# A change to a kernel

A Trainium2 kernel in Tile for eight cores. Each change is traced through the code before it is run; then its result is given, and at the end why.

## The inputs

From the reference program:

~~~python
D_MODEL = 2048
BATCH = 1
SEQ = 256
DEPTH = 1
CHUNK = 64
Q_BLOCK = 128
D_MIX = D_MODEL
M_HEADS = 4
M_DV = D_MIX // 2 // M_HEADS
M_DQK = M_DV // 2
M_QK = 2 * M_HEADS * M_DQK
CONV_W = 4
A_HEADS = 4
A_DV = D_MIX // 2 // A_HEADS
A_DQK = A_DV // 2
D_FF = -(-8 * D_MODEL // (3 * 256)) * 256
RMS_EPS = 1e-6
NEG = -1e30
IN_SIZES = (M_QK, M_HEADS * M_DV, M_HEADS * M_DV, M_HEADS, M_HEADS,
            A_HEADS * 2 * A_DQK, A_HEADS * 2 * A_DQK, A_HEADS * A_DV)
N_IN = sum(IN_SIZES)
kernel_name = 'hymba_mlstm_diffattn_block'
_drawn_inputs = setup_float32
def setup_float32(seed: int = 0) -> dict:
    key = jax.random.key(0)
    ks = jax.random.split(key, 20)
    f32 = jnp.float32
    def nrm(k, shape, scale):
        return jax.random.normal(k, shape, f32) * scale
    return {
        'x': nrm(ks[0], (BATCH, SEQ, D_MODEL), 1.0),
        'norm1_w': 1.0 + nrm(ks[1], (DEPTH, D_MODEL), 0.02),
        'w_in': nrm(ks[2], (DEPTH, D_MODEL, N_IN), D_MODEL ** -0.5),
        'conv_w': nrm(ks[3], (DEPTH, CONV_W, M_QK), CONV_W ** -0.5),
        'conv_b': nrm(ks[4], (DEPTH, M_QK), 0.02),
        'i_bias': nrm(ks[5], (DEPTH, M_HEADS), 0.1),
        'f_bias': jnp.linspace(3.0, 6.0, M_HEADS, dtype=f32)[None, :] + nrm(ks[6], (DEPTH, M_HEADS), 0.1),
        'm_norm_w': 1.0 + nrm(ks[7], (DEPTH, M_HEADS, M_DV), 0.02),
        'q_norm_w': 1.0 + nrm(ks[8], (DEPTH, A_DQK), 0.02),
        'k_norm_w': 1.0 + nrm(ks[9], (DEPTH, A_DQK), 0.02),
        'lambda_q1': nrm(ks[10], (DEPTH, A_DQK), 0.1),
        'lambda_k1': nrm(ks[11], (DEPTH, A_DQK), 0.1),
        'lambda_q2': nrm(ks[12], (DEPTH, A_DQK), 0.1),
        'lambda_k2': nrm(ks[13], (DEPTH, A_DQK), 0.1),
        'a_norm_w': 1.0 + nrm(ks[14], (DEPTH, A_HEADS, A_DV), 0.02),
        'w_out': nrm(ks[15], (DEPTH, D_MIX, D_MODEL), D_MIX ** -0.5),
        'norm2_w': 1.0 + nrm(ks[16], (DEPTH, D_MODEL), 0.02),
        'w_gate': nrm(ks[17], (DEPTH, D_MODEL, D_FF), D_MODEL ** -0.5),
        'w_up': nrm(ks[18], (DEPTH, D_MODEL, D_FF), D_MODEL ** -0.5),
        'w_down': nrm(ks[19], (DEPTH, D_FF, D_MODEL), D_FF ** -0.5),
    }
def setup_float32(seed=0):
    import zlib
    import numpy as np
    out = dict(_drawn_inputs(seed))
    spreads = {}
    factors = {'conv_b': 8.0,
     'i_bias': 8.0,
     'm_norm_w': 8.0,
     'q_norm_w': 4.743,
     'k_norm_w': 4.469,
     'a_norm_w': 5.546,
     'norm2_w': 4.558}
    for name, (base, spread) in spreads.items():
        noise = np.random.default_rng([zlib.crc32(name.encode()), seed]).standard_normal(out[name].shape)
        drawn = base * np.exp(spread * noise) if base else spread * noise
        out[name] = __import__('jax').numpy.asarray(drawn.astype(out[name].dtype))
    for name, factor in factors.items():
        out[name] = (out[name] * factor).astype(out[name].dtype)
    return out
def setup_inputs():
    return {k: jnp.asarray(v).astype(jnp.bfloat16) for k, v in setup_float32(0).items()}
~~~

## The kernel

This version passes the check below.

~~~python
import math
import numpy as np
import concourse.bass as bass
from concourse import mybir
from concourse.libnrt import (
    PhysicalAddress,
    get_dma_mask_from_physical,
    logical_to_physical_core_id,
)
BF = mybir.dt.bfloat16
F32 = mybir.dt.float32
F32R = mybir.dt.float32r
AF = mybir.ActivationFunctionType
ALU = mybir.AluOpType
AX = mybir.AxisListType.X
ET = mybir.EngineType
D = 2048
KT = 16
EPS = 1e-6
NEGBIG = -1e30
LAM_INIT = 0.8 - 0.6 * math.exp(-0.3 * 0)
ALL8 = ("core_a", "core_b", "hbm")
def input_shard_spec():
    return {
        "w_out": (None, None, ALL8),
        "w_gate": (None, None, ALL8),
        "w_up": (None, None, ALL8),
        "w_down": (None, None, ALL8),
        "norm2_w": (None, ALL8),
    }
def _flags():
    t = np.zeros((8, 8), np.float32)
    for r in range(8):
        p, j = r >> 1, r & 1
        t[r, 0] = 1.0 - j
        t[r, 1] = float(j)
        t[r, 2 + p] = 1.0
    return t
def kernel(tc, ins, outs):
    nc = tc.nc
    V, A, P, G, S = nc.vector, nc.scalar, nc.tensor, nc.gpsimd, nc.sync
    pid = nc.partition_id()
    def rng(e, lo, hi):
        return e.with_bounds(min_val=lo, max_val=hi, guaranteed_mod_val=0, out_of_modulus=1)
    pp_, jj = rng(pid >> 1, 0, 3), rng(pid & 1, 0, 1)
    gg, hh = rng(pid >> 2, 0, 1), rng((pid >> 1) & 1, 0, 1)
    import contextlib
    with contextlib.ExitStack() as es:
        cp = es.enter_context(tc.sbuf_pool(name="const", bufs=1))
        wp = es.enter_context(tc.sbuf_pool(name="work", bufs=2))
        ps = es.enter_context(tc.psum_pool(name="psum", bufs=8))
        def T(shape, dt, name):
            return cp.tile(shape, dt, name=name)
        def W(shape, dt, name, bufs=2):
            return wp.tile(shape, dt, name=name, tag=name, bufs=bufs)
        def PS(name, dt=F32):
            return ps.tile([128, 512 if dt == F32 else 1024], dt, name=name, tag="ps")
        ENG = {ET.PE, ET.Activation, ET.DVE, ET.Pool, ET.SP}
        es.enter_context(tc.manual_schedule(engines=ENG))
        x_sb = cp.tile([128, 2, D], BF, name="x_sb", tag="whx")
        xv = ins["x"][0].rearrange("(b p) d -> p b d", p=128)
        wA, wC, wB = [cp.tile([128, KT, 258], BF, name=n, tag="w8", bufs=3) for n in ("wA", "wC", "wB")]
        wG8 = T([128, KT, 8], BF, "wG8")
        wo = cp.tile([128, KT, 256], BF, name="wo", tag="whw")
        wgu = T([128, KT, 2, 704], BF, "wgu")
        xo = T([128, 2, 256], BF, "xo")
        win = ins["w_in"][0].rearrange("(k p) n -> p k n", p=128)
        offA = rng(3080 + jj * 1024 + pp_ * 256, 3080, 4872)
        offB = rng(1024 + jj * 4104 + pp_ * 256, 1024, 5896)
        offW = rng(hh * 512 + gg * 256, 0, 768)
        offC = rng((1 - jj) * (2048 + pp_ * 256) + jj * offW, 0, 2816)
        onesb = T([128, 128], BF, "onesb")
        V.memset(onesb[:], 1.0)
        n1r = T([16, 128], BF, "n1r")
        qkr = T([2, 128], BF, "qkr")
        cwr = T([8, 128], BF, "cwr")
        fl = T([128, 8], F32, "fl")
        ifb = T([128, 2, 4], BF, "ifb")
        vec = T([8, 128], BF, "vec")
        n2r = T([2, 128], BF, "n2r")
        cbr = T([128, 256], BF, "cbr")
        V.memset(cbr[:], 0.0)
        flags_d = nc.inline_tensor(_flags(), "flags_tab")
        S.dma_start(out=x_sb[:, 0, 0:1024], in_=xv[:, 0, 0:1024])
        S.dma_start(out=n1r[:], in_=ins["norm1_w"][0].rearrange("(k p) -> k p", p=128))
        S.dma_start(out=x_sb[:, 0, 1024:2048], in_=xv[:, 0, 1024:2048])
        chain = []
        dmy = T([128, 1], F32, "dummy")
        A.activation(dmy[:], onesb[:, 0:1], AF.Softplus)
        chain.append(A.dma_start(out=wA[:, 0:4, 0:256], in_=win[:, 0:4, bass.ds(offA, 256)]))
        A.dma_start(out=fl[:], in_=flags_d[bass.ds(pid, 1), :].to_broadcast([128, 8]))
        A.dma_start(out=qkr[0:1, :], in_=ins["q_norm_w"][0:1, :])
        A.dma_start(out=qkr[1:2, :], in_=ins["k_norm_w"][0:1, :])
        small = [
            (vec[0:2, :], ins["m_norm_w"][0, bass.ds(pp_, 1), :].rearrange("o (u p) -> (o u) p", p=128)),
            (wG8[:], win[:, :, 3072:3080]),
            (vec[2:4, :], ins["a_norm_w"][0, bass.ds(pp_, 1), :].rearrange("o (u p) -> (o u) p", p=128)),
        ]
        wq = []
        def wdma(out, in_, n_small=0):
            wq.append((out, in_, n_small))
        def w_issue(n, after=None):
            for _ in range(min(n, len(wq))):
                out, in_, n_small = wq.pop(0)
                d = S.dma_start(out=out, in_=in_)
                deps = [chain[-4]] if len(chain) >= 6 else []
                if after is not None:
                    deps.append(after)
                    after = None
                for x in deps:
                    tc.add_manual_dep(
                        d.ins,
                        x.ins.name,
                        mybir.DependencyInfo(mybir.DependencyClass.Sync, mybir.DependencyReason.DATA),
                        reason="throttle",
                    )
                chain.append(d)
                for _ in range(n_small):
                    if small:
                        o, i = small.pop(0)
                        S.dma_start(out=o, in_=i)
        for s in range(1, 4):
            wdma(wA[:, 4 * s : 4 * s + 4, 0:256], win[:, 4 * s : 4 * s + 4, bass.ds(offA, 256)], s - 1)
        for s in range(4):
            wdma(wC[:, 4 * s : 4 * s + 4, 0:256], win[:, 4 * s : 4 * s + 4, bass.ds(offC, 256)])
        wdma(x_sb[:, 1, 0:1024], xv[:, 1, 0:1024])
        for s in range(4):
            wdma(wB[:, 4 * s : 4 * s + 4, 0:256], win[:, 4 * s : 4 * s + 4, bass.ds(offB, 256)])
        wdma(x_sb[:, 1, 1024:2048], xv[:, 1, 1024:2048])
        wdma(xo[:], xv[:, :, bass.ds(pid * 256, 256)])
        wov = ins["w_out"][0].rearrange("(k p) n -> p k n", p=128)
        for s in range(4):
            wdma(wo[:, 4 * s : 4 * s + 4, :], wov[:, 4 * s : 4 * s + 4, :])
        gv = ins["w_gate"][0].rearrange("(k p) n -> p k n", p=128)
        uv = ins["w_up"][0].rearrange("(k p) n -> p k n", p=128)
        for i, v in enumerate((gv, uv)):
            for s in range(0, 16, 4):
                wdma(wgu[:, s : s + 4, i, 0:256], v[:, s : s + 4, 0:256])
        for s in range(0, 16, 2):
            for i, v in enumerate((gv, uv)):
                wdma(wgu[:, s : s + 2, i, 256:704], v[:, s : s + 2, 256:704])
        dv = ins["w_down"][0]
        wd = [cp.tile([128, 8, 2, 258], BF, name=f"wd{c}", tag="w8", bufs=3) for c in range(3)]
        for c in range(3):
            for r in range(0, 8, 4):
                for t in range(2):
                    q0 = (2 * c + t) * 128
                    dq = dv.rearrange("(r q) c -> q r c", r=8)
                    if (c, t) == (2, 1):
                        h = r // 4
                        wdma(wd[c][64 * h : 64 * h + 64, 0:4, t, 0:256], dq[q0 : q0 + 64, h:8:2, :])
                    else:
                        n = 2 if (c, t, r) == (0, 1, 4) else 4
                        for r_ in range(r, r + 4, n):
                            wdma(wd[c][:, r_ : r_ + n, t, 0:256], dq[q0 : q0 + 128, r_ : r_ + n, :])
        w_issue(8)
        id32 = T([128, 128], F32, "id32")
        G.memset(id32[:], 0.0)
        G.affine_select(out=id32[:], in_=id32[:], compare_op=ALU.not_equal, fill=1.0, base=0,
                        pattern=[[-1, 128]], channel_multiplier=1)
        idb = T([128, 128], BF, "idb")
        G.tensor_copy(idb[:], id32[:])
        ones32 = T([128, 128], F32, "ones32")
        tri32 = T([128, 128], F32, "tri32")
        zero32 = T([128, 256], F32, "zero32")
        trim = T([128, 128], F32, "trim")
        mrow = T([128, 2, 128], BF, "mrow")
        for u in range(2):
            G.dma_start(out=cwr[4 * u : 4 * u + 4, :], in_=ins["conv_w"][0, :, bass.ds(offW + u * 128, 128)])
        junk = cp.tile([128, D], BF, name="junk", tag="junk", bufs=1)
        vc1 = T([128, 16], F32, "vc1")
        qkc = T([128, 2], F32, "qkc")
        vcb = T([128, 8], F32, "vcb")
        wcol = T([128, 1], F32, "wcol")
        vc = T([128, 8], F32, "vc")
        g2 = T([128, 2], F32, "g2")
        dg = T([128, 8, 128], BF, "dg")
        selm, sela, oh = fl[:, 0:1], fl[:, 1:2], fl[:, 2:6]
        xT = [cp.tile([128, KT, 128], BF, name=f"xT{b}", tag=f"wht{b}") for b in range(2)]
        r1 = T([128, 2], F32, "r1")
        epsr = T([128, 2], F32, "epsr")
        r1b = [T([128, 128], F32, f"r1b{b}") for b in range(2)]
        ct = T([128, 2, 3 + 256], BF, "ct")
        sAll = T([128, 2, 2, 128], F32R, "sAll")
        sA = [sAll[:, b, :, :] for b in range(2)]
        rA = [T([128, 2, 128], F32R, f"rA{b}") for b in range(2)]
        sC = [T([128, 2, 128], BF, f"sC{b}") for b in range(2)]
        rC = [T([128, 2, 128], BF, f"rC{b}") for b in range(2)]
        vt = T([128, 2, 256], BF, "vt")
        acol = T([128, 2], F32, "acol")
        Mb = T([128, 2, 128], F32, "Mb")
        em = T([128, 2], F32, "em")
        Et = [T([128, b + 1, 128], F32, f"Et{b}") for b in range(2)]
        wgT = [T([128, 2, 128], F32, f"wgT{b}") for b in range(2)]
        mixT = [T([128, 2, 128], BF, f"mixT{b}") for b in range(2)]
        mixall = [T([128, 8, 2, 128], BF, f"mixall{b}") for b in range(2)]
        x1m = [T([128, 129], F32, f"x1m{b}") for b in range(2)]
        x1all = [T([128, 8, 129], F32, f"x1all{b}") for b in range(2)]
        x1v = [t[:].rearrange("p r f -> p (r f)").bitcast(BF).rearrange("p (r f) -> p r f", r=8) for t in x1all]
        x1r = [T([128, 256], BF, f"x1r{b}") for b in range(2)]
        r2h = [T([128, 1], F32, f"r2h{b}") for b in range(2)]
        r2b = [T([128, 128], F32, f"r2b{b}") for b in range(2)]
        hm = [[T([128, 2, 128], BF, f"hm{b}_{c}") for c in range(3)] for b in range(2)]
        hall = [[T([128, 8, 2, 128], BF, f"hall{b}_{c}") for c in range(3)] for b in range(2)]
        om = [T([128, n], BF, f"om{i}") for i, n in enumerate((256, 128, 128))]
        oall = [T([128, 8, n], BF, f"oall{i}") for i, n in enumerate((256, 128))]
        ofin = T([128, 4, 258], BF, "ofin")
        for t in oall + [ofin]:
            V.memset(t[:].rearrange("p r c -> p (r c)").bitcast(F32), 0.0)
        shared = [t[:] for lst in (rA, rC, mixall, x1all, oall, [ofin]) for t in lst]
        shared += [t[:] for l2 in hall for t in l2]
        cc = es.enter_context(
            tc.collective(replica_groups=[list(range(8))], shared_outs=shared, sems=13)
        )
        sems = list(cc.sems)
        G.dma_start(out=ifb[:, 0, :], in_=ins["i_bias"][0:1, :].to_broadcast([128, 4]))
        G.dma_start(out=ifb[:, 1, :], in_=ins["f_bias"][0:1, :].to_broadcast([128, 4]))
        G.dma_start(out=cbr[0:1, :], in_=ins["conv_b"][0:1, bass.ds(offW, 256)])
        zrow = T([128, 128], BF, "zrow")
        V.memset(zrow[:], 0.0)
        mhalf = T([128, 2], F32, "mhalf")
        V.memset(mhalf[:], -0.5)
        V.memset(ones32[:], 1.0)
        onesr = T([128, 128], F32R, "onesr")
        V.tensor_copy(onesr[:], ones32[:])
        def lam_loads():
            for i, nm in enumerate(("lambda_q1", "lambda_k1", "lambda_q2", "lambda_k2")):
                G.dma_start(out=vec[4 + i : 5 + i, :], in_=ins[nm][0:1, :])
        def late_loads():
            G.affine_select(out=tri32[:], in_=ones32[:], compare_op=ALU.is_ge, fill=0.0, base=0,
                            pattern=[[1, 128]], channel_multiplier=-1)
            G.affine_select(out=trim[:], in_=zero32[:, 0:128], compare_op=ALU.is_ge, fill=-NEGBIG, base=0,
                            pattern=[[1, 128]], channel_multiplier=-1)
        def n2_load():
            G.dma_start(out=n2r[:], in_=ins["norm2_w"][0].rearrange("(k p) -> k p", p=128))
        def rsqrt(out, v, eps, n=1):
            t = W([128, n], F32, f"rs_t{n}")
            V.tensor_scalar(t[:], v, eps, None, ALU.add)
            G.tensor_tensor(out=out, in0=t[:], in1=mhalf[:, 0:n], op=ALU.pow)
        def ag(dst, src, pat="R p f -> S p R f"):
            sem = sems.pop(0)
            inc = cc.remote_dma_broadcast_einops(dst, src, remote_sem=sem, repeat=pat)
            cc.wait_inc(sem, inc, acquire=[dst])
        def send_A(b):
            sem = sems.pop(0)
            for arm in tc.SwitchCoreId([ET.Pool]):
                pd = logical_to_physical_core_id(arm.logical ^ 1, arm.node_id_4, trn_type="TRN2")
                mask = get_dma_mask_from_physical(arm.pa.phys, pd)
                assert bin(mask).count("1") == 16
                cc.remote_dma(rA[b][:], sA[b],
                              remote_sem=sem,
                              pid=PhysicalAddress.from_phys(pd).pnc, routing_id=arm.pa.rid, dma_engine_mask=mask)
            cc.wait_inc(sem, 16, acquire=[rA[b][:]])
        def send_C(b):
            sem = sems.pop(0)
            for arm in tc.SwitchCoreId([ET.Pool]):
                lg = arm.logical
                base, i = lg - lg % 4, lg % 4
                for u in range(2):
                    dst = base + 2 * u + (0 if i & 1 else 1)
                    pd = logical_to_physical_core_id(dst, arm.node_id_4, trn_type="TRN2")
                    mask = get_dma_mask_from_physical(arm.pa.phys, pd)
                    assert bin(mask).count("1") == 16
                    cc.remote_dma(rC[b][:, i >> 1, :], sC[b][:, u, :], remote_sem=sem,
                                  pid=PhysicalAddress.from_phys(pd).pnc, routing_id=arm.pa.rid,
                                  dma_engine_mask=mask)
            cc.wait_inc(sem, 32, acquire=[rC[b][:]])
        def warm(n):
            p_ = PS("warm")
            for _ in range(n):
                P.matmul(p_[:, 0:128], onesb[:], onesb[:], start=True, stop=True)
        def n1_cols():
            p_ = PS("pn1", BF)
            P.transpose(p_[:, 0:16], n1r[:], idb[0:16, 0:16])
            V.tensor_copy(vc1[:], p_[:, 0:16])
            V.memset(zero32[:], 0.0)
            V.memset(mrow[:], 0.0)
            V.memset(ct[:, :, 0:3], 0.0)
            V.memset(mrow[0:1, 0, 0:64], 1.0)
            V.memset(mrow[0:1, 1, 64:128], NEGBIG)
        def proj_T(b, c, act=False, defer=False, ret=False):
            p_ = PS("pxT", BF)
            for i in range(4):
                k = 4 * c + i
                P.transpose(p_[:, i * 128 : i * 128 + 128], x_sb[:, b, k * 128 : k * 128 + 128], idb[:])
            def ev():
                for i in range(4):
                    A.activation(xT[b][:, 4 * c + i, :], p_[:, i * 128 : i * 128 + 128], AF.Copy,
                                 scale=vc1[:, 4 * c + i : 4 * c + i + 1])
            if defer:
                return ev
            if ret:
                return lambda: V.tensor_tensor(
                    out=xT[b][:, 4 * c : 4 * c + 4, :], in0=p_[:, 0:512].rearrange("p (k t) -> p k t", k=4),
                    in1=vc1[:, 4 * c : 4 * c + 4].unsqueeze(2).to_broadcast([128, 4, 128]), op=ALU.mult)
            if not act:
                V.tensor_tensor(out=xT[b][:, 4 * c : 4 * c + 4, :],
                                in0=p_[:, 0:512].rearrange("p (k t) -> p k t", k=4),
                                in1=vc1[:, 4 * c : 4 * c + 4].unsqueeze(2).to_broadcast([128, 4, 128]), op=ALU.mult)
            else:
                ev()
        ssxs = [T([128, 2], F32, f"ssx{b}") for b in range(2)]
        def x_sq(b, h):
            A.activation(junk[:, 0:1024], x_sb[:, b, h * 1024 : h * 1024 + 1024], AF.Square,
                         scale=D**-0.5, accum_out=ssxs[b][:, h : h + 1])
        def x_fin(b):
            ssx = ssxs[b]
            vx = W([128, 1], F32, "vx")
            V.tensor_tensor(out=vx[:], in0=ssx[:, 0:1], in1=ssx[:, 1:2], op=ALU.add)
            rsqrt(r1[:, b : b + 1], vx[:], EPS)
            V.tensor_scalar(epsr[:, b : b + 1], vx[:], EPS, EPS * EPS, ALU.mult, ALU.add)
        def gates_mm(b):
            pg = PS("pg")
            for k in range(KT):
                P.matmul(pg[:, 0:2], xT[b][:, k, :], wsel[:, k, :], start=(k == 0), stop=(k == KT - 1))
            return pg
        def r1_diag(b):
            d = W([128, 128], F32R, "d1")
            V.tensor_scalar(d[:], id32[:], r1[:, b : b + 1], None, ALU.mult)
            return d
        def r1_rows(b, d):
            p_ = PS("pr1")
            P.matmul(p_[:, 0:128], onesr[:], d[:], start=True, stop=True)
            A.activation(r1b[b][:], p_[:, 0:128], AF.Copy)
        gt = T([128, 2, 2], F32, "gt")
        spt = T([128, 2], F32, "spt")
        pfs = T([128, 2], F32, "pfs")
        ea = T([128, 2, 128], F32, "ea")
        def gates_a(b, pg):
            V.scalar_tensor_tensor(gt[:, b, :], pg, r1[:, b : b + 1], bif[:], ALU.mult, ALU.add)
            A.activation(spt[:, b : b + 1], gt[:, b, 1:2], AF.Softplus, scale=-1.0)
        def gates_f(b, mid=None):
            pf = PS("pf")
            P.matmul(pf[:, 0:1], tri32[:], spt[:, b : b + 1], start=True, stop=(b == 0))
            if b == 1:
                P.matmul(pf[:, 0:1], ones32[:], spt[:, 0:1], start=False, stop=True)
            if mid:
                mid()
            V.tensor_copy(pfs[:, b : b + 1], pf[:, 0:1])
            V.tensor_tensor(out=acol[:, b : b + 1], in0=gt[:, b, 0:1], in1=pf[:, 0:1], op=ALU.add)
        def gates_b(b):
            da = W([128, 128], F32R, "da")
            V.tensor_scalar(da[:], id32[:], acol[:, b : b + 1], None, ALU.mult)
            return da
        def gates_c(b, da):
            gates_c1(b, da)
            gates_c2(b)
        def gates_c1(b, da):
            pa = PS("pa")
            P.matmul(pa[:, 0:128], onesr[:], da[:], start=True, stop=True)
            V.tensor_tensor_scan(out=Mb[:, b, :], data0=zero32[:, 0:128], data1=pa[:, 0:128],
                                 initial=(NEGBIG if b == 0 else Mb[:, 0, 127:128]), op0=ALU.add, op1=ALU.max)
        def gates_c2(b):
            V.tensor_tensor(out=ea[:, b, :], in0=Mb[:, b, :], in1=trim[:], op=ALU.add)
        def gates_e(b):
            A.activation(Et[b][:, b, :], ea[:, b, :], AF.Exp, scale=-1.0, bias=acol[:, b : b + 1])
        def gates_d(b):
            mc = W([128, 1], F32, "mc")
            jk = W([128, 128], F32, "jk")
            V.scalar_tensor_tensor(jk[:], Mb[:, b, :], 1.0, id32[:], ALU.mult, ALU.mult, accum_out=mc[:])
            return mc
        def gates_m(b, mc):
            gates_m1(b, mc)
            gates_m2(b, mc)
        def gates_m1(b, mc):
            V.tensor_tensor(out=mc[:], in0=pfs[:, b : b + 1], in1=mc[:], op=ALU.subtract)
        def gates_m2(b, mc):
            V.tensor_scalar(mc[:], mc[:], 47.0, None, ALU.min)
            A.activation(em[:, b : b + 1], mc[:], AF.Exp)
            if b == 1:
                A.activation(Et[1][:, 0, :], Mb[:, 1, :], AF.Exp, scale=-1.0, bias=acol[:, 0:1])
        wsel = wA[:, :, 256:258]
        bif = T([128, 2], F32, "bif")
        cm = T([128, 1], F32, "cm")
        SC = 128 ** -0.5
        hs = T([128, 2], F32, "hs")
        epsm, epsa = T([128, 1], F32, "epsm"), T([128, 1], F32, "epsa")
        def sel_prep():
            V.tensor_scalar(epsm[:], selm, EPS, None, ALU.mult)
            V.tensor_scalar(epsa[:], sela, EPS, None, ALU.mult)
            V.tensor_scalar(hs[:, 0:1], selm, 0.5, None, ALU.mult)
            V.tensor_scalar(hs[:, 1:2], sela, 1.0 - LAM_INIT, None, ALU.mult)
            p_ = PS("pqk", BF)
            P.transpose(p_[:, 0:2], qkr[:], idb[0:2, 0:2])
            V.tensor_copy(qkc[:], p_[:, 0:2])
            sm = T([128, 2], F32, "sm")
            V.tensor_scalar(sm[:, 0:1], selm, SC, None, ALU.mult)
            V.tensor_scalar(cm[:], selm, 0.25 * SC, None, ALU.mult)
            V.tensor_scalar(sm[:, 1:2], qkc[:, 1:2], sela, None, ALU.mult)
            V.scalar_tensor_tensor(wcol[:], qkc[:, 0:1], sm[:, 0:1], sm[:, 1:2], ALU.mult, ALU.add)
        def gate_prep():
            tw = T([128, KT * 2, 4], F32, "tw")
            V.tensor_tensor(out=tw[:], in0=wG8[:].rearrange("p k (a h) -> p (k a) h", a=2),
                            in1=oh.unsqueeze(1).to_broadcast([128, KT * 2, 4]), op=ALU.mult)
            with nc.allow_low_precision(reason="one nonzero term"):
                V.tensor_reduce(out=wsel, in_=tw[:].rearrange("p (k a) h -> p k a h", a=2), axis=AX, op=ALU.add)
        def bias_prep():
            tb2 = T([128, 2, 4], F32, "tb2")
            V.tensor_tensor(out=tb2[:], in0=ifb[:], in1=oh.unsqueeze(1).to_broadcast([128, 2, 4]), op=ALU.mult)
            V.tensor_reduce(out=bif[:], in_=tb2[:], axis=AX, op=ALU.add)
        def vec_T():
            p_ = PS("pv", BF)
            P.transpose(p_[:, 0:8], vec[:], idb[0:8, 0:8])
            return p_
        def vec_C(p_):
            V.tensor_copy(vc[:], p_[:, 0:8])
        def n2_cols():
            p_ = PS("pv", BF)
            P.transpose(p_[:, 0:2], n2r[:], idb[0:2, 0:2])
            V.tensor_copy(g2[:], p_[:, 0:2])
        def conv_diag():
            p_ = PS("pcw", BF)
            P.transpose(p_[:, 0:8], cwr[:], idb[0:8, 0:8])
            V.tensor_copy(vcb[:], p_[:, 0:8])
        def conv_dg(i0, i1):
            for i in range(i0, i1):
                V.tensor_scalar(dg[:, i, :], idb[:], vcb[:, i : i + 1], None, ALU.mult)
        gcol = T([128, 2, 2], F32, "gcol")
        nlam = T([128, 1], F32, "nlam")
        def lam_lp():
            lp = T([128, 2], F32, "lp")
            V.tensor_tensor(out=lp[:], in0=vc[:, 4:8:2], in1=vc[:, 5:8:2], op=ALU.mult)
            return lp
        def lam_gcol():
            V.tensor_scalar(gcol[:, 0, :], vc[:, 0:2], hs[:, 0:1], None, ALU.mult)
            V.scalar_tensor_tensor(gcol[:, 1, :], vc[:, 2:4], hs[:, 1:2], gcol[:, 0, :], ALU.mult, ALU.add)
        def lam_b(lp):
            pl = PS("pl")
            P.matmul(pl[:, 0:2], ones32[:], lp[:], start=True, stop=True)
            le = T([128, 2], F32, "le")
            A.activation(le[:], pl[:, 0:2], AF.Exp)
            return le
        def lam_c1(le):
            V.tensor_tensor(out=nlam[:], in0=le[:, 1:2], in1=le[:, 0:1], op=ALU.subtract)
        def lam_c2():
            V.tensor_scalar(nlam[:], nlam[:], LAM_INIT, None, ALU.subtract)
        def proj(b, w, name, k0=0, k1=KT, p_=None, n=256):
            p_ = p_ or PS(name)
            for k in range(k0, k1):
                P.matmul(p_[:, 0:n], xT[b][:, k, :], w[:, k, 0:n], start=(k == 0), stop=(k == KT - 1))
            return p_
        def A_norm(b, pA, mid=None):
            ssa = W([128, 2], F32, "ssa")
            jk = W([128, 128], BF, "jka")
            for c in range(2):
                A.activation(jk[:], pA[:, c * 128 : c * 128 + 128], AF.Square, scale=128**-0.5,
                             accum_out=ssa[:, c : c + 1])
            ra = W([128, 2], F32, "ra")
            if b == 1 and mid:
                mid()
            rsqrt(ra[:], ssa[:], epsr[:, b : b + 1], 2)
            if b == 0 and mid:
                mid()
            an = W([128, 256], F32, "an")
            V.tensor_tensor(out=an[:].rearrange("p (c d) -> p c d", c=2),
                            in0=pA[:, 0:256].rearrange("p (c d) -> p c d", c=2),
                            in1=ra[:].unsqueeze(2).to_broadcast([128, 2, 128]), op=ALU.mult)
            return an
        def A_send(b, an):
            pt = PS("ptA")
            for c in range(2):
                P.transpose(pt[:, c * 128 : c * 128 + 128], an[:, c * 128 : c * 128 + 128], id32[:])
            i_ = V.tensor_scalar(sA[b], pt[:, 0:256].rearrange("p (c t) -> p c t", c=2), wcol[:], None, ALU.mult)
            send_A(b)
            return i_
        def C_proj(b, k0=0, k1=KT, p_=None):
            p_ = p_ or [PS("pC"), PS("pC")]
            for k in range(k0, k1):
                for u in range(2):
                    P.matmul(p_[u][:, 0:128], wC[:, k, u * 128 : u * 128 + 128], xT[b][:, k, :],
                             start=(k == 0), stop=(k == KT - 1))
            return p_
        def C_evac(b, p_):
            for u in range(2):
                V.tensor_tensor(out=ct[:, u, 3 + b * 128 : 131 + b * 128], in0=p_[u][:, 0:128], in1=r1b[b][:], op=ALU.mult)
        def C_conv_mm(b):
            py = PS("py")
            for u in range(2):
                o = py[:, u * 128 : u * 128 + 128]
                P.matmul(o, cbr[:, u * 128 : u * 128 + 128], onesb[:], start=True, stop=False)
                for w in range(4):
                    P.matmul(o, dg[:, 4 * u + w, :],
                             ct[:, u, b * 128 + w : b * 128 + w + 128], start=False, stop=(w == 3))
            return py
        def C_conv_act(b, py):
            th = W([128, 256], F32, "thc")
            A.activation(th[:], py[:, 0:256], AF.Tanh, scale=0.5)
            return V.scalar_tensor_tensor(sC[b][:].rearrange("p u t -> p (u t)"), th[:], 1.0, py[:, 0:256], ALU.add, ALU.mult)
        def o_gate(b):
            tg = W([128, 2, 128], BF, "tg")
            A.activation(tg[:], ct[:, :, 3 + b * 128 : 131 + b * 128], AF.Tanh, scale=0.5)
            return tg
        def o_gate_w(b, tg):
            for u in range(2):
                G.tensor_scalar(wgT[b][:, u, :], tg[:, u, :], gcol[:, 0, u : u + 1], gcol[:, 1, u : u + 1], ALU.mult, ALU.add)
        def B_evac(b, pB):
            A.activation(vt[:, b, :], pB[:, 0:256], AF.Copy, scale=r1[:, b : b + 1])
        def M_qk(b):
            K = 128 * (b + 1)
            nb = b + 1
            pS = PS("pS")
            for c in range(2):
                P.matmul(pS[:, c * K : c * K + K], rA[b][:, c, :], sAll[:, 0:nb, c, :], start=True, stop=False)
                P.matmul(pS[:, c * K + K - 128 : c * K + K], mrow[:, 0, :], mrow[:, 1, :], start=False, stop=True)
            return pS
        mx_i = [None]
        def M_max(b, pS):
            K = 128 * (b + 1)
            mx = W([128, 2], F32, "mx")
            mx_i[0] = V.tensor_reduce(out=mx[:], in_=pS[:, 0 : 2 * K].rearrange("p (c k) -> p c k", c=2), axis=AX, op=ALU.max,
                            negate=True)
            return mx
        def M_exp(b, pS, mx):
            K = 128 * (b + 1)
            e = W([128, 2, K], BF, f"e{b}", 1)
            rs_ = W([128, 2], F32, "rsum")
            for c in (1, 0):
                A.activation(e[:, c, :], pS[:, c * K : (c + 1) * K], AF.Exp, bias=mx[:, c : c + 1],
                             accum_out=rs_[:, c : c + 1])
            return e, rs_
        def M_pr(b, e, rs_, mid=None):
            K = 128 * (b + 1)
            co = W([128, 1], F32, "co")
            rc = W([128, 1], F32, "rc")
            V.reciprocal(rc[:], rs_[:, 1:2])
            V.scalar_tensor_tensor(co[:], rs_[:, 0:1], nlam[:], rc[:], ALU.mult, ALU.mult)
            if mid:
                mid()
            pr = W([128, K], BF, f"pr{b}", 1)
            V.scalar_tensor_tensor(pr[:], e[:, 1, :], co[:], e[:, 0, :], ALU.mult, ALU.add)
            return pr
        def M_rsa(b, rs_):
            rsa = W([128, 1], F32, "rsa")
            V.tensor_scalar(rsa[:], rs_[:, 0:1], epsa[:], None, ALU.mult)
            V.tensor_tensor(out=rsa[:], in0=rsa[:], in1=rs_[:, 0:1], op=ALU.mult)
            return rsa
        def M_w(b):
            K = 128 * (b + 1)
            pM = PS("pM")
            for s in range(b + 1):
                P.matmul(pM[:, s * 128 : s * 128 + 128], rC[s][:, 1, :], rC[b][:, 0, :], start=True, stop=True)
            return pM
        def M_wt(b, pM):
            K = 128 * (b + 1)
            wt = W([128, K], BF, f"wt{b}", 1)
            V.scalar_tensor_tensor(wt[:], pM[:, 0:K], cm[:], Et[b][:].rearrange("p s t -> p (s t)"), ALU.mult, ALU.mult)
            return wt
        def M_blend(b, pr, wt):
            return M_blend2(b, M_prT(b, pr), wt)
        def M_prT(b, pr):
            pP = PS("pP", BF)
            for s in range(b + 1):
                P.transpose(pP[:, s * 128 : s * 128 + 128], pr[:, s * 128 : s * 128 + 128], idb[:])
            return pP
        def M_blend2(b, pP, wt):
            K = 128 * (b + 1)
            cbm = W([128, K], BF, f"cbm{b}", 1)
            V.scalar_tensor_tensor(cbm[:], pP[:, 0:K], sela, wt[:], ALU.mult, ALU.add)
            return cbm
        def M_pv(b, cbm, rsa, mid=None, mid2=None):
            pO = PS("pO")
            pN = PS("pN")
            for s in range(b + 1):
                P.matmul(pN[:, 0:1], cbm[:, s * 128 : s * 128 + 128], onesb[:, 0:1], start=(s == 0), stop=(s == b))
                P.matmul(pO[:, 0:256], cbm[:, s * 128 : s * 128 + 128], vt[:, s, :], start=(s == 0), stop=(s == b))
            jk = W([128, 256], BF, "jkm")
            ssm = W([128, 1], F32, "ssm")
            A.activation(jk[:], pO[:, 0:256], AF.Square, scale=1.0 / 16, accum_out=ssm[:])
            if mid:
                mid()
            dn = W([128, 1], F32, "dn")
            V.scalar_tensor_tensor(dn[:], pN[:, 0:1], -1.0, em[:, b : b + 1], ALU.mult, ALU.max)
            V.tensor_tensor(out=dn[:], in0=pN[:, 0:1], in1=dn[:], op=ALU.max)
            e2 = W([128, 1], F32, "e2")
            V.scalar_tensor_tensor(e2[:], dn[:], epsm[:], dn[:], ALU.mult, ALU.mult)
            rm, rv = W([128, 1], F32, "rm"), W([128, 1], F32, "rv")
            V.scalar_tensor_tensor(rv[:], e2[:], rsa[:], ssm[:], ALU.add, ALU.add)
            G.tensor_tensor(out=rm[:], in0=rv[:], in1=mhalf[:, 0:1], op=ALU.pow)
            if mid2:
                mid2()
            y = W([128, 256], BF, "y")
            V.tensor_scalar(y[:], pO[:, 0:256], rm[:], None, ALU.mult)
            return y
        def M_send(b, y):
            pY = PS("pY", BF)
            for u in range(2):
                P.transpose(pY[:, u * 128 : u * 128 + 128], y[:, u * 128 : u * 128 + 128], idb[:])
            mix_i = V.tensor_tensor(out=mixT[b][:].rearrange("p u t -> p (u t)"), in0=pY[:, 0:256],
                            in1=wgT[b][:].rearrange("p u t -> p (u t)"), op=ALU.mult)
            ag(mixall[b][:].rearrange("p r u t -> p r (u t)"), mixT[b][:].rearrange("p u t -> p (u t)"))
            return mix_i
        def O_mm(b, u, mid=None):
            pX = PS("pX")
            P.matmul(pX[:, 0:128], xo[:, b, u * 128 : u * 128 + 128], idb[:], start=True, stop=False)
            for r in range(8):
                if r == 4 and mid:
                    mid()
                for u2 in range(2):
                    kt = (r & 1) * 8 + (r >> 1) * 2 + u2
                    P.matmul(pX[:, 0:128], wo[:, kt, u * 128 : u * 128 + 128], mixall[b][:, r, u2, :], start=False,
                             stop=(r == 7 and u2 == 1))
            return pX
        def O_evac(b, u, pX, sq):
            if u == 0:
                sq = W([128, 2, 128], BF, "sq")
            A.activation(sq[:, u, :], pX[:, 0:128], AF.Square, scale=D**-0.5)
            o = x1m[b][:, 64 * u : 64 * u + 64].bitcast(BF)
            if u == 0:
                return sq, V.tensor_scalar(o, pX[:, 0:128], g2[:, u : u + 1], None, ALU.mult)
            A.activation(o, pX[:, 0:128], AF.Copy, scale=g2[:, u : u + 1])
        def O_send(b, pXs, sq, mid=None):
            pq = PS("pq")
            for u in range(2):
                P.matmul(pq[:, 0:1], sq[:, u, :], onesb[:, 0:1], start=(u == 0), stop=(u == 1))
            x1_i = V.tensor_copy(x1m[b][:, 128:129], pq[:, 0:1])
            ag(x1all[b][:], x1m[b][:])
            x1t = W([128, 256], BF, "x1t")
            for u in range(2):
                A.activation(x1t[:, u * 128 : u * 128 + 128], pXs[u][:, 0:128], AF.Copy)
            return x1t, x1_i
        def out_proj(b, mid=None, mid0=None):
            p0 = O_mm(b, 0, mid0)
            sq, i = O_evac(b, 0, p0, None)
            if mid:
                mid(i)
            p1 = O_mm(b, 1)
            O_evac(b, 1, p1, sq)
            return [p0, p1], sq
        def half(i):
            return rng(jj * 128, 0, 128) if i == 0 else rng(128 - jj * 128, 0, 128)
        def out_res(b, x1t):
            pR = PS("pR", BF)
            for u in range(2):
                P.transpose(pR[:, u * 128 : u * 128 + 128], x1t[:, u * 128 : u * 128 + 128], idb[:])
            if b == 0:
                A.activation(x1r[b][:], pR[:, 0:256], AF.Copy)
            else:
                for i in range(2):
                    A.activation(x1r[b][:, i * 128 : i * 128 + 128], pR[:, bass.ds(half(i), 128)], AF.Copy)
        def norm2(b, mid=None, split=False):
            s2 = W([128, 1], F32, "s2")
            V.tensor_reduce(out=s2[:], in_=x1all[b][:, :, 128:129].rearrange("p r o -> p (r o)"),
                            axis=AX, op=ALU.add)
            r2 = W([128, 1], F32, "r2")
            rsqrt(r2[:], s2[:], EPS)
            if mid:
                mid()
            if split:
                return r2
            return norm2_b(b, r2)
        def norm2_b(b, r2):
            V.tensor_scalar(r2h[b][:], r2[:], 0.5, None, ALU.mult)
            d2 = W([128, 128], F32R, "d2")
            V.tensor_scalar(d2[:], id32[:], r2[:], None, ALU.mult)
            return d2
        def norm2_rows(b, d2):
            p2 = PS("p2")
            P.matmul(p2[:, 0:128], onesr[:], d2[:], start=True, stop=True)
            A.activation(r2b[b][:], p2[:, 0:128], AF.Copy)
        wl = cp.tile([128, KT, 128], BF, name="wl", tag="junk", bufs=1)
        def wl_prep():
            for i in range(2):
                V.tensor_copy(wl[:, :, 64 * i : 64 * i + 64], wgu[:, :, i, 640:704])
        def ffn_chunk(b, c, hooks=(), defer=False):
            hooks = list(hooks)
            def hook():
                if hooks:
                    h = hooks.pop(0)
                    if h:
                        h()
            pg = PS("pG")
            if c < 2:
                for i in range(2):
                    for t in range(2):
                        o = pg[:, (2 * i + t) * 128 : (2 * i + t) * 128 + 128]
                        f0 = (2 * c + t) * 128
                        for k in range(KT):
                            P.matmul(o, wgu[:, k, i, f0 : f0 + 128], x1v[b][:, k // 2, (k % 2) * 128 : (k % 2) * 128 + 128],
                                     start=(k == 0), stop=(k == KT - 1))
                        hook()
                tg = W([128, 2, 128], F32, "ftg")
                V.tensor_tensor(out=tg[:], in0=pg[:, 0:256].rearrange("p (a t) -> p a t", a=2),
                                in1=r2b[b][:].unsqueeze(1).to_broadcast([128, 2, 128]), op=ALU.mult)
                th = W([128, 2, 128], F32, "fth")
                A.activation(th[:], tg[:], AF.Tanh, scale=0.5)
                def fin():
                    V.scalar_tensor_tensor(th[:], th[:], 1.0, tg[:], ALU.add, ALU.mult)
                    V.tensor_tensor(out=hm[b][c][:], in0=th[:], in1=pg[:, 256:512].rearrange("p (a t) -> p a t", a=2),
                                    op=ALU.mult)
                    if not defer:
                        h_ag(b, c)
                return fin if defer else fin()
            else:
                for i in range(3):
                    o = pg[:, i * 128 : i * 128 + 128]
                    for k in range(KT):
                        lhsT = wgu[:, k, i, 512:640] if i < 2 else wl[:, k, :]
                        P.matmul(o, lhsT, x1v[b][:, k // 2, (k % 2) * 128 : (k % 2) * 128 + 128],
                                 start=(k == 0), stop=(k == KT - 1))
                    hook()
                c2_evac(b, pg[:, 0:128], pg[:, 128:256], pg[0:64, 256:384], pg[64:128, 256:384])
            h_ag(b, c)
        def c2_evac(b, g0, u0, g1, u1):
            ul = W([64, 128], F32, "ul")
            A.activation(ul[:], u1, AF.Copy, scale=selm[0:64, :])
            tg = W([128, 2, 128], F32, "ftg")
            V.tensor_tensor(out=tg[:, 0, :], in0=g0, in1=r2b[b][:], op=ALU.mult)
            V.tensor_tensor(out=tg[0:64, 1, :], in0=g1, in1=r2b[b][0:64, :], op=ALU.mult)
            th = W([128, 2, 128], F32, "fth")
            A.activation(th[:, 0, :], tg[:, 0, :], AF.Tanh, scale=0.5)
            A.activation(th[0:64, 1, :], tg[0:64, 1, :], AF.Tanh, scale=0.5)
            V.scalar_tensor_tensor(th[:, 0, :], th[:, 0, :], 1.0, tg[:, 0, :], ALU.add, ALU.mult)
            V.scalar_tensor_tensor(th[0:64, 1, :], th[0:64, 1, :], 1.0, tg[0:64, 1, :], ALU.add, ALU.mult)
            V.tensor_tensor(out=hm[b][2][:, 0, :], in0=th[:, 0, :], in1=u0, op=ALU.mult)
            V.tensor_tensor(out=hm[b][2][0:64, 1, :], in0=th[0:64, 1, :], in1=ul[:], op=ALU.mult)
            A.activation(th[64:128, 1, :], th[0:64, 1, :], AF.Copy)
            V.scalar_tensor_tensor(hm[b][2][64:128, 1, :], th[64:128, 1, :], sela[64:128, :], u1, ALU.mult, ALU.mult)
        def h_ag(b, c):
            if c == 0:
                hsem[b] = [sems.pop(0), 0]
            hsem[b][1] += cc.remote_dma_broadcast_einops(
                hall[b][c][:].rearrange("p r a t -> p r (a t)"), hm[b][c][:].rearrange("p a t -> p (a t)"),
                remote_sem=hsem[b][0], repeat="R p f -> S p R f")
            if c == 2:
                cc.wait_inc(hsem[b][0], hsem[b][1], acquire=[t[:] for t in hall[b]])
        hsem = {}
        def ffn_k(b, hooks, pre):
            p1, pg_, pu_ = PS("pG"), PS("pG"), PS("pG")
            P.matmul(p1[:].rearrange("p (a t) -> p a t", a=4), zrow[:],
                     onesb[:].unsqueeze(1).to_broadcast([128, 4, 128]), start=True, stop=False)
            def rhs(k):
                return x1v[b][:, k // 2, (k % 2) * 128 : (k % 2) * 128 + 128]
            for k in range(KT):
                if k in hooks:
                    hooks[k]()
                for i in range(2):
                    for t in range(2):
                        o = (2 * i + t) * 128
                        P.matmul(p1[:, o : o + 128], wgu[:, k, i, 256 + t * 128 : 384 + t * 128], rhs(k),
                                 start=False, stop=(k == KT - 1 and o == 384))
                for i, p_ in enumerate((pg_, pu_)):
                    P.matmul(p_[:, 0:128], wgu[:, k, i, 512:640], rhs(k), start=(k == 0), stop=(k == KT - 1))
            tg = W([128, 2, 128], F32, "ftg")
            th = W([128, 2, 128], F32, "fth")
            V.tensor_tensor(out=tg[:], in0=p1[:, 0:256].rearrange("p (a t) -> p a t", a=2),
                            in1=r2b[b][:].unsqueeze(1).to_broadcast([128, 2, 128]), op=ALU.mult)
            A.activation(th[:], tg[:], AF.Tanh, scale=0.5)
            V.scalar_tensor_tensor(th[:], th[:], 1.0, tg[:], ALU.add, ALU.mult)
            V.tensor_tensor(out=hm[b][1][:], in0=th[:], in1=p1[:, 256:512].rearrange("p (a t) -> p a t", a=2), op=ALU.mult)
            h_ag(b, 1)
            p3 = PS("pG")
            for k in range(KT):
                P.matmul(p3[:, 0:128], wl[:, k, :], rhs(k), start=(k == 0), stop=(k == KT - 1))
            pre()
            c2_evac(b, pg_[:, 0:128], pu_[:, 0:128], p3[0:64, 0:128], p3[64:128, 0:128])
            h_ag(b, 2)
        wh = []
        def wh_alloc():
            for i in range(2):
                wh.append([cp.tile([128, 32, 128], BF, name=f"whb{i}", tag=("whx", "whw")[i]),
                           cp.tile([128, 16, 128], BF, name=f"whs{i}", tag=f"wht{i}")])
        def wd_halves(c, t):
            n = 4 if (c, t) == (2, 1) else 8
            for i, eng in ((0, V.tensor_copy), (1, A.copy)):
                s0 = (16 * c + 8 * t) % 32
                eng(wh[i][c // 2][:, s0 : s0 + n, :], wd[c][:, 0:n, t, bass.ds(half(i), 128)])
        def down_mm(b, c, pD, cols, n):
            pD = pD or PS("pD")
            for t in range(2):
                if (c, t) == (2, 1):
                    if b not in hps:
                        hps[b] = W([128, 4, 128], BF, "hp")
                        V.tensor_tensor(out=hps[b][:], in0=hall[b][2][:, 0:8:2, 1, :], in1=hall[b][2][:, 1:8:2, 1, :], op=ALU.add)
                    for i in range(4):
                        P.matmul(pD[:, 0:n], hps[b][:, i, :], cols(2, 1, i), start=False, stop=(i == 3))
                    break
                for r in range(8):
                    P.matmul(pD[:, 0:n], hall[b][c][:, r, t, :], cols(c, t, r),
                             start=(c == 0 and t == 0 and r == 0), stop=False)
            return pD
        hps = {}
        def down_fin(b, pD, i, c0=0, c1=256):
            V.scalar_tensor_tensor(om[i][:], pD[:, 0 : c1 - c0], r2h[b][:], x1r[b][:, c0:c1], ALU.mult, ALU.add)
            o = outs[0][0, b * 128 : b * 128 + 128, :]
            if i == 2:
                A.activation(ofin[:, 0, 0:128], om[i][:], AF.Copy)
                gather(om[i], lambda r: ofin[:, r // 2, (r % 2) * 128 : (r % 2) * 128 + 128], ofin[:])
                for j in (0, 2):
                    S.dma_start(out=o.rearrange("p (j q) -> p j q", j=4)[:, j : j + 2, 128:384], in_=ofin[:, j : j + 2, 0:256])
                return
            A.activation(oall[i][:, 0, :], om[i][:], AF.Copy)
            gather(om[i], lambda r: oall[i][:, r, :], oall[i][:])
            if i == 0:
                for r in range(0, 8, 2):
                    S.dma_start(out=o.rearrange("p (r c) -> p r c", r=8)[:, r : r + 2, :], in_=oall[0][:, r : r + 2, :])
            else:
                S.dma_start(out=o.rearrange("p (j q c) -> p j q c", j=4, q=4)[:, :, 0:4:3, :],
                            in_=oall[1][:].rearrange("p (j h) c -> p j h c", h=2))
        def gather(m, slot, al):
            sem = sems.pop(0)
            total = 3 * 16 + 4 * 8
            for arm in tc.SwitchCoreId([ET.Pool]):
                r = arm.logical % 8
                if r == 0:
                    cc.wait_inc(sem, total, acquire=[al])
                else:
                    pd = logical_to_physical_core_id(arm.logical - r, arm.node_id_4, trn_type="TRN2")
                    mask = get_dma_mask_from_physical(arm.pa.phys, pd)
                    assert bin(mask).count("1") == (16 if r < 4 else 8)
                    cc.remote_dma(slot(r), m[:], remote_sem=sem,
                                  pid=PhysicalAddress.from_phys(pd).pnc, routing_id=arm.pa.rid,
                                  dma_engine_mask=mask)
        st = {}
        warm(24)
        n1_cols()
        proj_T(0, 0)
        proj_T(0, 1)
        proj_T(0, 2)
        x_sq(0, 0)
        x_sq(0, 1)
        x_fin(0)
        lam_loads()
        proj_T(0, 3)
        d10 = r1_diag(0)
        pA0 = proj(0, wA, "pA", 0, 8)
        conv_diag()
        sel_prep()
        proj(0, wA, "pA", 8, 12, pA0)
        proj(0, wA, "pA", 12, 16, pA0)
        an0 = A_norm(0, pA0, lambda: (gate_prep(), conv_dg(0, 2)))
        r1_rows(0, d10)
        late_loads()
        warm(12)
        pC0 = C_proj(0, 0, 4)
        pg0 = gates_mm(0)
        bias_prep()
        w_issue(4, A_send(0, an0))
        C_proj(0, 4, 8, pC0)
        n2_load()
        gates_a(0, pg0[:, 0:2])
        conv_dg(2, 8)
        C_proj(0, 8, 16, pC0)
        gates_f(0, lambda: C_evac(0, pC0))
        p_v = vec_T()
        tg0 = o_gate(0)
        da0 = gates_b(0)
        vec_C(p_v)
        lp = lam_lp()
        lam_gcol()
        o_gate_w(0, tg0)
        py0 = C_conv_mm(0)
        sC_i = C_conv_act(0, py0)
        send_C(0)
        w_issue(8, sC_i)
        x_sq(1, 0)
        pS0 = M_qk(0)
        mx0 = M_max(0, pS0)
        gates_c1(0, da0)
        le = lam_b(lp)
        st["T10"] = proj_T(1, 0, defer=True)
        lam_c1(le)
        gates_c2(0)
        lam_c2()
        mc0 = gates_d(0)
        pB0 = proj(0, wB, "pB", 0, 10)
        es0 = M_exp(0, pS0, mx0)
        gates_e(0)
        st["T10"]()
        pr0 = M_pr(0, *es0, lambda: gates_m1(0, mc0))
        gates_m2(0, mc0)
        pM0 = M_w(0)
        wt0 = M_wt(0, pM0)
        proj(0, wB, "pB", 10, 14, pB0)
        pP0 = M_prT(0, pr0)
        proj(0, wB, "pB", 14, 16, pB0)
        B_evac(0, pB0)
        cb0 = M_blend2(0, pP0, wt0)
        rsa0 = M_rsa(0, es0[1])
        st["T11"] = proj_T(1, 1, defer=True)
        st["T12"] = proj_T(1, 2, ret=True)
        y0 = M_pv(0, cb0, rsa0, st["T11"], st["T12"])
        pC1 = C_proj(1, 0, 4)
        pA1 = proj(1, wA, "pA", 0, 4, None, 258)
        pB1 = proj(1, wB, "pB", 0, 4)
        st["T13"] = proj_T(1, 3, defer=True)
        x_sq(1, 1)
        st["T13"]()
        C_proj(1, 4, 7, pC1)
        mix_i = M_send(0, y0)
        x_fin(1)
        w_issue(3, mix_i)
        d11 = r1_diag(1)
        proj(1, wA, "pA", 4, 16, pA1, 258)
        proj(1, wB, "pB", 4, 8, pB1)
        C_proj(1, 7, 10, pC1)
        an1 = A_norm(1, pA1)
        r1_rows(1, d11)
        n2_cols()
        gates_a(1, pA1[:, 256:258])
        C_proj(1, 10, 14, pC1)
        pX0, sq0 = out_proj(0, None, lambda: w_issue(1, A_send(1, an1)))
        C_proj(1, 14, 15, pC1)
        x1t0, x1_i = O_send(0, pX0, sq0)
        w_issue(3, x1_i)
        C_proj(1, 15, 16, pC1)
        gates_f(1, lambda: C_evac(1, pC1))
        da1 = gates_b(1)
        proj(1, wB, "pB", 8, 10, pB1)
        py1 = C_conv_mm(1)
        C_conv_act(1, py1)
        send_C(1)
        pS1 = M_qk(1)
        mx1 = M_max(1, pS1)
        w_issue(10, mx_i[0])
        gates_c1(1, da1)
        gates_c2(1)
        es1 = M_exp(1, pS1, mx1)
        gates_e(1)
        gates_m(1, gates_d(1))
        pr1 = M_pr(1, *es1)
        rsa1 = M_rsa(1, es1[1])
        proj(1, wB, "pB", 10, 16, pB1)
        B_evac(1, pB1)
        tg1 = o_gate(1)
        def h_0():
            st["r2"] = norm2(0, lambda: st.update(wt1=M_wt(1, M_w(1))), True)
            o_gate_w(1, tg1)
        def h_1():
            st["cb1"] = M_blend(1, pr1, st["wt1"])
            st["d20"] = norm2_b(0, st["r2"])
        def h_2():
            st["y1"] = M_pv(1, st["cb1"], rsa1)
        def h_3():
            norm2_rows(0, st["d20"])
            out_res(0, x1t0)
        def h_send1():
            w_issue(5, M_send(1, st["y1"]))
            st["fin00"]()
        def h_o1():
            st["o1"] = out_proj(1)
        def h_os1():
            st["x1t1"], i = O_send(1, *st["o1"])
            w_issue(100, i)
            h_ag(0, 0)
            wl_prep()
        st["fin00"] = ffn_chunk(0, 0, [h_0, h_1, h_2, h_3], defer=True)
        ffn_k(0, {2: h_send1, 10: h_o1, 12: h_os1}, lambda: st.update(d21=norm2(1)))
        out_res(1, st["x1t1"])
        ffn_chunk(1, 0, [None, lambda: norm2_rows(1, st["d21"])])
        wh_alloc()
        wd_halves(0, 0)
        ffn_chunk(1, 1)
        wd_halves(0, 1)
        ffn_chunk(1, 2)
        wd_halves(1, 0)
        wd_halves(1, 1)
        wd_halves(2, 0)
        wd_halves(2, 1)
        pD0 = None
        for c in range(3):
            pD0 = down_mm(0, c, pD0, lambda c, t, r: wd[c][:, r, t, 0:256], 256)
        down_fin(0, pD0, 0)
        for i in range(2):
            pD1 = None
            for c in range(3):
                pD1 = down_mm(1, c, pD1, lambda c, t, r: wh[i][c // 2][:, (16 * c + 8 * t) % 32 + r, :], 128)
            down_fin(1, pD1, 1 + i, i * 128, i * 128 + 128)
~~~

## The check

Each version is built for the chip and then run in the instruction-level simulator with its race detector on. The run must end, and the outputs must be finite and agree with the reference within bounds. A version can fail by a data race, a semaphore race, a deadlock, NaN or inf, wrong values, a read of memory that it has not written, or a refusal by the build. The simulator fills memory that was never written with NaN and refuses most reads of bytes that still belong to an earlier tile. Tile gives a tile its slot at its first write; tiles of one tag take their slots in the order in which the code first writes them, while other ready work may be reordered; a deadlock over slots is found when the kernel is built.

## Change 1, to the kernel above

~~~diff
--- before.py
+++ after.py
@@ -943,8 +943,8 @@
             w_issue(100, i)
             h_ag(0, 0)
             wl_prep()
-        st["fin00"] = ffn_chunk(0, 0, [h_0, h_1, h_2, h_3], defer=True)
-        ffn_k(0, {2: h_send1, 10: h_o1, 12: h_os1}, lambda: st.update(d21=norm2(1)))
+        st["fin00"] = ffn_chunk(0, 0, [None, h_0, h_1, h_2], defer=True)
+        ffn_k(0, {1: h_3, 4: h_send1, 11: h_o1, 13: h_os1}, lambda: st.update(d21=norm2(1)))
         out_res(1, st["x1t1"])
         ffn_chunk(1, 0, [None, lambda: norm2_rows(1, st["d21"])])
         wh_alloc()
~~~

### Trace

1. The diff, hunk by hunk. Line one changes the hook list of `ffn_chunk(0, 0, ...)` from `[h_0, h_1, h_2, h_3]` to `[None, h_0, h_1, h_2]`. It touches the times of `norm2(0, ...)`, `M_w(1)`, `M_blend`, `M_pv` and the PSUM tag `ps`. Line two changes the hooks of `ffn_k(0, ...)`: `h_3` is now at k=1, `h_send1` at 4 (was 2), `h_o1` at 11 (was 10), `h_os1` at 13 (was 12). It touches `r2b[0]`, `x1r[0]`, the tiles `p2` and `pR`, and the issue place of the sends. No shape or semaphore constant changes.

2. Hook times in `ffn_chunk`, run by hand. `hook()` is called once after each (i,t) group of sixteen matmuls. The (0,0) call pops `None`, and `if h:` skips it. Then (0,1) runs `h_0`, (1,0) runs `h_1` and (1,1) runs `h_2`. The list is now empty and `h_3` has not run. Before the change, the (1,1) call ran `h_3`.

3. Data between the moved hooks. `h_0` writes `st["r2"]` and `st["wt1"]`; `h_1` reads both and writes `cb1` and `d20`; `h_2` reads `cb1` and writes `y1`; `h_3` reads `d20` and `x1t0`. The relative order h_0, h_1, h_2, h_3 is kept, and `h_send1` at k=4 comes after `h_2`. The Python names all exist when used, so no lookup fails.

4. What follows the fourth hook inside `ffn_chunk`? The next lines are `V.tensor_tensor(out=tg[:], in0=pg[:, 0:256]..., in1=r2b[b][:].unsqueeze(1).to_broadcast([128, 2, 128]), op=ALU.mult)` and then the Tanh. Does `defer=True` put this off? The inner `def fin()` holds only the `scalar_tensor_tensor` on `th`, the product into `hm[b][c]` and the optional `h_ag`. The `tg` multiply stands before `def fin()` and is traced at once. With b=0 it reads all 128x128 float32 of `r2b[0]`.

5. Who writes `r2b[0]` before that read? The tile is made by `T([128, 128], F32, f"r2b{b}")`, and `tile()` writes nothing. A search for `r2b` finds one writer, `A.activation(r2b[b][:], p2[:, 0:128], AF.Copy)` in `norm2_rows`. `norm2_rows(0, ...)` is called only from `h_3`. No memset covers it: the loop of zeroing memsets runs over `oall + [ofin]` only. After the change `h_3` runs in `ffn_k` at k=1, traced after `ffn_chunk` has returned. The suspicion is therefore followed to a failure.

6. Could dependency tracking repair the order? Dependencies come from the access history in traced order. The read is traced first, so the later Copy becomes a write after a read and has to come behind it. The kernel also runs under `manual_schedule` for all five engines. The vector multiply thus meets bytes that no instruction has written, in a tile that has not even received its slot by a first write. Unwritten SBUF is NaN in the simulator, so the multiply would carry NaN into `tg`, `th` and `hm[0][0]`, but the unwritten read itself comes earlier.

7. Second reader of `r2b[0]`: in `ffn_k` the `tg` multiply and `c2_evac` come after the k loop, so `h_3` at k=1 precedes them. `x1r[0]` is written by `out_res(0, x1t0)` in `h_3` and first read in `down_fin(0, ...)`, far later. Those two close.

8. Do the PSUM slots still suffice, since a slot deadlock would be met in the build? There are eight in tag `ps`. At k=1 the held ones are `pG` of chunk 0 (until `fin00` at k=4), `p1`, `pg_` and `pu_`: four. `p2` and `pR` make six, and each is drained by a ScalarE Copy that needs nothing later. At k=4 `pY` is used, and `fin00` frees the chunk's bank. At k=11 and 13 three `ffn_k` banks plus two `pX` and one `pq` make six. No slot cycle appears.

9. Semaphores: `sems.pop(0)` order. `M_send(1)` pops first, then `O_send(1)`, then `h_ag(0, 0)`, as before, on every core. The move from 2/10/12 to 4/11/13 keeps that order, and `hm[0][0]` is still filled by `fin00` before `h_ag(0, 0)`. `wl_prep()` at k=13 precedes the `wl` matmuls after the loop.

10. Weighing. The one fault is certain on every schedule: `r2b[0]` is read by chunk 0's gate multiply before its sole writer. It would be met as a read of never-written memory, ahead of any NaN in an output. A refusal by the builder over a tile without a slot would be the same fault seen earlier. The forecast is a failed check by an unwritten read.

Verdict before the run: it reads memory that it has not written, or goes out of bounds (chance of passing: 3 in 100).

### Result

The version read memory that it had not written, or went out of bounds.

~~~text
concourse.bass_interp.WorkerFailure: Worker process crashed during simulation: 1 (exit code 1), 2 (exit code 1), 3 (exit code 1), 4 (exit code 1), 5 (exit code 1), 6 (exit code 1), 7 (exit code 1), 8 (exit code 1)
Worker 1 raised RuntimeError: Attempt to read data for sbuf tensor r2b0_210 (id: 76) accessed memory that's uninitialized
(The other workers' errors are in this exception's `raised`, and on stderr.)
~~~

## Trying a fix

Step 5 found this: Worker 1's `r2b0_210` (id: 76) is `r2b[0]`, whose only writer then stood in `h_3`, after chunk 0's `tg` multiply. The repair puts `norm2_rows(0, ...)` at the end of `h_2`, the last hook before that read, and leaves `out_res` at k=1.

~~~diff
--- before.py
+++ after.py
@@ -931,6 +931,6 @@
         def h_2():
             st["y1"] = M_pv(1, st["cb1"], rsa1)
+            norm2_rows(0, st["d20"])
         def h_3():
-            norm2_rows(0, st["d20"])
             out_res(0, x1t0)
         def h_send1():
~~~

`h_1` makes `d20`, then `h_2` fills `r2b[0]` before the multiply. At `h_2` the tag `ps` holds `pG`, `pO`, `pN` and `p2`, four of eight. The later `h_send1` was a possible second fault: 37 weight loads precede it, covering both `wgu` halves through k=9, and its five more come at k=4, before k=10 needs them. `x1t0` is still read before `x1t1` is made. A hidden scheduling fault is a small risk. Chance of passing: 94 in 100.

The patched version passed the check.

The pass confirms that the unwritten read is gone and that the check finds no second fault behind it; the patched version was not run on a chip. The patch cures the fault by order. It gives up the delay for `norm2_rows(0, ...)`, which is back in the fourth hook, while `out_res` and the sends keep their later places. The end of `h_1`, just after `d20` is made, would likely serve too; that was not run.

## Why change 1 failed

Dependency tracking orders accesses as they are traced: it makes a read wait for an earlier write, and cannot bring a later write in front of a read. Before the change, `h_3` as the fourth hook protected the multiply, because that call is the last one before it; `defer=True` never did, since it postpones only `fin`.

The program itself is at fault and not only the simulator's rule, though no chip was run: as traced it multiplies the gate by bytes that it has not yet written.

The trace in hindsight. The forecast was right. Steps 4 and 5 decided it: the multiply stands outside `fin`, and `r2b[0]` has one writer, which the change traces later.

The result settles step 10's doubt: the simulator met the read, so the build did not refuse the tile. Step 8's slot count and step 9's semaphore order could not be judged from this run beyond the build passing. The patched version keeps `out_res` at k=1 and the hooks at 4, 11 and 13, and it passed, which agrees with both steps.

To carry over. When a hook that writes a tile is moved past a function with a deferred tail, check which of that function's reads are really inside the deferred closure. The bytes must have been written, in traced order, before each read outside the closure, and before the call of the closure for the reads inside it.
